# A change to a kernel

A Trainium2 kernel in Tile. Each change is traced through the code before it is run; then its result is given, and at the end why.

## The inputs

From the reference program:

~~~python
D_MODEL = 1024
BATCH = 1
SEQ = 1024
DEPTH = 1
DEC_BATCH = 8
DEC_SEQ = 1
PAST_LEN = 256
PAGE_SIZE = 128
N_HEADS = 16
HEAD_DIM = 64
KV_HEADS = 4
Q_PER_KV = N_HEADS // KV_HEADS
ATTN_SCALE = HEAD_DIM ** -0.5
IDX_HEADS = 8
IDX_DIM = 64
IDX_SCALE = IDX_DIM ** -0.5
IDX_W_SCALE = IDX_HEADS ** -0.5
TOPK_MAX = 256
QBLK = 128
D_SGU = D_MODEL
SGU_GROUPS = 8
SGU_CH = D_SGU // SGU_GROUPS
CHUNK = 128
D_FF = 4 * D_MODEL
PLE_DIM = 256
EPS = 1e-6
IN_SPLITS = (N_HEADS * HEAD_DIM, KV_HEADS * HEAD_DIM, KV_HEADS * HEAD_DIM,
             IDX_HEADS * IDX_DIM, IDX_DIM, IDX_HEADS, D_SGU, D_SGU, D_MODEL, D_MODEL)
IN_WIDTH = sum(IN_SPLITS)
kernel_name = "dsa_gmlp_gated_hybrid_step"
_first_inputs = setup_inputs
_narrow_inputs = setup_inputs
~~~

The reference program's inputs, by name, type and shape:

~~~text
x_prompt: float32 [1, 1024, 1024]
x_sample: float32 [8, 1, 1024]
cache_k: float32 [1, 20, 128, 4, 64]
cache_v: float32 [1, 20, 128, 4, 64]
cache_kidx: float32 [1, 20, 128, 64]
page_table: int32 [8, 2]
p_prompt: float32 [1, 1, 1024, 256]
p_sample: float32 [1, 8, 1, 256]
g_mix: float32 [1, 1024]
w_in: float32 [1, 1024, 6216]
g_q: float32 [1, 64]
g_k: float32 [1, 64]
g_sgu: float32 [1, 1024]
w_s: float32 [1, 8, 128, 128]
b_s: float32 [1, 8, 128]
w_o: float32 [1, 1024, 1024]
g_ffn: float32 [1, 1024]
w_up: float32 [1, 1024, 4096]
w_down: float32 [1, 4096, 1024]
g_ple: float32 [1, 1024]
w_pg: float32 [1, 1024, 1024]
w_p: float32 [1, 256, 1024]
~~~

## The kernel

This version passes the check below. Parts that the changes do not touch are left out, as marked.

~~~python
from contextlib import ExitStack
import concourse.bass as bass
import concourse.tile as tile
from concourse import mybir
from concourse._compat import with_exitstack
from concourse.masks import make_identity
F32 = mybir.dt.float32
F32R = mybir.dt.float32r
I32 = mybir.dt.int32
AF = mybir.ActivationFunctionType
ALU = mybir.AluOpType
PSUM = bass.MemoryType.PSUM
DRAM = bass.MemoryType.DRAM
P = 128
D = 1024
S = 1024
NB = 8
T = S + NB
G = T // 3
KC = D // P
NT = S // P
HQ = 16
HKV = 4
HD = 64
HI = 8
PAST = 256
NPG = 2
LD = PAST + 1
# ... lines 29 to 34 stand in the diff
NSLOT = 37
AHEAD = {"q": -800.0, "k": -800.0, "v": -800.0, "ga": -800.0, "vb": -800.0, "u": -1500.0}
GROUP_NS = 3530.0
TAKEN = -3.2e38
FUTURE = -3.0e38
BETWEEN = -3.1e38
HIDE = -1e30
GROUPS = [(0, G), (G, 2 * G), (2 * G, 3 * G)]
LATE = [(TOPK, TOPK + (T - TOPK) // 2), (TOPK + (T - TOPK) // 2, T)]
class Counted:
    def __init__(self, eng, count):
        self._eng, self._count = eng, count
    def __getattr__(self, name):
        fn = getattr(self._eng, name)
        def call(*args, **kw):
            self._count(name, args, kw)
            return fn(*args, **kw)
        return call
@with_exitstack
def step_kernel(ctx, tc, xT, pT, w_in, w_o, w_up, w_down, w_pg, w_p, gv, gqk, wsT, b_s,
                cache_k, cache_v, cache_ki, pages, yT, kT, kiT, v_nat, vn_nat, vnsT):
    nc = tc.nc
    act, pool, sp = nc.scalar, nc.gpsimd, nc.sync
    clock = {"pe": 0.0, "dve": 0.0, "pump": False}
    def columns(ap):
        n = 1
        for d in ap.shape[1:]:
# ... lines 62 to 69 left out
    def count_dve(name, args, kw):
        out = kw.get("in_values") if name == "match_replace" else kw.get("in_") if name == "max" else None
        if out is None:
# ... lines 73 to 77 left out
    cst = ctx.enter_context(tc.tile_pool(name="cst", bufs=1))
    big = ctx.enter_context(tc.tile_pool(name="slots", bufs=1))
    sml = ctx.enter_context(tc.tile_pool(name="small", bufs=1))
    ps = ctx.enter_context(tc.tile_pool(name="ps", bufs=1, space=PSUM))
    drm = ctx.enter_context(tc.tile_pool(name="drm", bufs=1, space=DRAM))
    ctx.enter_context(tc.manual_schedule())
    def slot(name, shape=(P, T), dt=F32):
        return big.tile(list(shape), dt, name=name, tag="s", bufs=NSLOT)
    def part(name):
        return big.tile([P, G], F32, name=name, tag="part", bufs=3)
    def wide(name, dt=F32):
        return big.tile([P, KC, T], dt, name=name, tag="wide", bufs=1)
    def small(name, shape, dt=F32, bufs=1):
        return sml.tile(list(shape), dt, name=name, tag=name, bufs=bufs)
    def bank(name):
        return ps.tile([P, 512], F32, name=name, tag="mm", bufs=4)
    def bank2(name):
        return ps.tile([P, 1024], F32, name=name, tag="big", bufs=2)
    mm = pe.matmul
    deferred = []
    background = []
    def later(n, fn):
        deferred.append([n, fn])
    def pump(ahead):
        clock["pump"] = True
        while background and clock["dve"] < clock["pe"] + GROUP_NS + ahead:
            try:
                if next(background[0]) is None:
                    break
            except StopIteration:
                background.pop(0)
# ... lines 109 to 111 left out
    def drip():
        if tiny:
            tiny.pop(0)()
    def tick(ahead=None):
        for gen in list(paced):
            if next(gen, None) is None:
                paced.remove(gen)
        due = []
        for d in deferred:
            d[0] -= 1
            if d[0] <= 0:
                due.append(d)
        for d in due:
            deferred.remove(d)
            d[1]()
        while tiny:
            drip()
        if ahead is not None:
            pump(ahead)
    def flush():
        while deferred or tiny:
            while tiny:
                drip()
# ... lines 135 to 145 stand in the diff
        if n < len(plan) and n not in raws:
            src, k, _ = plan[n]
            raws[n] = slot("wraw", [P, k, P])
            sp.dma_start(out=raws[n], in_=src)
    def split_weight(n):
        if n < len(plan) and n not in halves:
            load_weight(n)
            _, k, eng = plan[n]
            hi = slot("whi", [P, k, P], F32R)
            lo = slot("wlo", [P, k, P], F32R)
            act.copy(hi, raws[n])
            eng.tensor_tensor(out=lo, in0=raws[n], in1=hi.bitcast(F32), op=ALU.subtract)
            halves[n] = (hi, lo)
    def weight():
# ... lines 160 to 172 stand in the diff
        n = len(A[0])
        for a, b in groups:
            p = bank("acc")
            for k in range(n):
                for w, x in ((hi, A[0]), (hi, A[1]), (lo, A[0])):
# ... lines 178 to 194 stand in the diff
    def split_scaled(src, hi, lo, g):
        act.activation(hi, src, AF.Copy, scale=g)
        dve.scalar_tensor_tensor(out=lo, in0=src, scalar=g, in1=hi.bitcast(F32),
                                 op0=ALU.mult, op1=ALU.subtract)
    QT = T - 3 * 2 * P
    def token_sums(sq, sel, then, make, wait):
        p = make("hst")
        for j in range(4):
            mm(p[32 * j:32 * j + 32, :QT], sel, sq[:, 2 * P * j:2 * P * j + QT], start=True, stop=True)
        st = part("hss")
        act.copy(st[:, :QT], p[:, :QT])
        def turn():
            t = make("hsp")
            for n in range(2):
                pe.transpose(t[:, n * P:(n + 1) * P], st[:, n * P:(n + 1) * P], ident)
            pe.transpose(t[:NB, 2 * P:3 * P], st[:, 2 * P:QT], ident)
            then(t[:, :2 * P].rearrange("p (s j c) -> p j s c", s=2, j=4), t[:NB, 2 * P + 96:3 * P])
        wait(1, turn)
    def by_pairs(a):
        return a.rearrange("p (j s) -> p j s", s=2)
    def inv_rms(sq, n, name, then, make=bank2, wait=later):
        r = small(name, [P, NT + 1])
        pool.memset(r, 1.0)
        def power(prompt, new):
            dve.tensor_scalar(by_pairs(r[:, :NT]), prompt[:, :, :, 0], 1.0 / n, EPS, op0=ALU.mult, op1=ALU.add)
            dve.tensor_scalar(r[:NB, NT:], new[:, 0:1], 1.0 / n, EPS, op0=ALU.mult, op1=ALU.add)
            pool.tensor_tensor(out=r, in0=r, in1=half[:, :NT + 1], op=ALU.pow)
            then(r)
        token_sums(sq, ones, power, make, wait)
    def along_tokens(r, name):
        R = slot(name)
        p = bank2("rb")
        for t in range(NT):
            pe.transpose(p[:, t * P:(t + 1) * P], r[:, t:t + 1].to_broadcast([P, P]), ident)
        q = bank2("rbd")
        pe.transpose(q[:, :NB], r[:NB, NT:NT + 1].to_broadcast([NB, P]), ident[:NB, :NB])
        act.copy(R[:, :S], p)
        act.copy(R[:, S:], q[:, :NB])
        return R
    def across(out, col):
        n = col.shape[0]
        mm(out, col.to_broadcast([n, 64]), ident[:n, :n], start=True, stop=True)
    FIRST, W1_AT, LAG, IN_AT, WARM = 2, 4, 3, 2, 8
    raws[0] = slot("wraw", [P, KC, P])
    x0s = [slot("x0") for _ in range(KC)]
    sp.dma_start(out=raws[0][:, :FIRST], in_=w_in[0][:, :FIRST])
    gvt = cst.tile([P, 4, KC], F32, name="gvt")
    act.dma_start(out=gvt, in_=gv)
    for a, b in GROUPS:
        sp.dma_start(out=x0s[0][:, a:b], in_=xT[0][:, a:b])
    sp.dma_start(out=x0s[1], in_=xT[1])
    sp.dma_start(out=raws[0][:, FIRST:], in_=w_in[0][:, FIRST:])
    for k in range(2, KC):
        if k == W1_AT:
            load_weight(1)
        sp.dma_start(out=x0s[k], in_=xT[k])
    load_weight(2)
    gqkt = cst.tile([P, 2], F32, name="gqkt")
    sp.dma_start(out=gqkt, in_=gqk)
# ... lines 254 to 259 left out
    pair = cst.tile([P, 32], F32, name="pair")
    pool.memset(pair, 0.0)
    pool.memset(pair[0:64, 0:1], 1.0)
    pool.memset(pair[64:128, 1:2], 1.0)
    warm = bank("warm")
    for _ in range(WARM):
        mm(warm[:, :P], ident, ident, start=True, stop=True)
    halves[0] = slot("whi", [P, KC, P], F32R), slot("wlo", [P, KC, P], F32R)
    def split_first(ks):
        hi, lo = halves[0]
        act.copy(hi[:, ks], raws[0][:, ks])
        dve.tensor_tensor(out=lo[:, ks], in0=raws[0][:, ks], in1=hi[:, ks].bitcast(F32), op=ALU.subtract)
    def square_input(k):
        if k % 2:
            act.activation(x0s[k], x0s[k], AF.Square)
# ... lines 275 to 277 left out
    xh, xl = [], []
    for k in range(KC):
        h, l = slot("xh", dt=F32R), slot("xl", dt=F32R)
        for a, b in GROUPS if k == 0 else [(0, T)]:
            split_scaled(x0s[k][:, a:b], h[:, a:b], l[:, a:b], gvt[:, 0, k:k + 1])
        xh.append(h)
        xl.append(l)
        if k == W1_AT - 1:
            split_weight(1)
        if k:
            square_input(k - 1)
        if k == 1:
            split_first(slice(FIRST, KC))
    square_input(KC - 1)
    split_weight(2)
    accsq = x0s[0]
    for k in range(1, KC):
        dve.tensor_tensor(out=accsq, in0=accsq, in1=x0s[k], op=ALU.add)
    X = (xh, xl)
# ... lines 297 to 302 left out
    qis_all = wide("qis", F32R)
# ... lines 304 to 306 left out
    def split_heads(q, a, b, p, then=None):
        for h in range(2):
            o = 64 * h
            act.copy(q[h][o:o + 64, a:b], p[o:o + 64])
        if then:
            then()
        for h in range(2):
            o, x = 64 * h, 64 - 64 * h
            dve.tensor_tensor(out=q[h][x:x + 64, a:b], in0=p[o:o + 64], in1=q[h][o:o + 64, a:b].bitcast(F32),
                              op=ALU.subtract)
    def index_queries(c, a, b, p):
        split_heads(qis[2 * c:2 * c + 2], a, b, p)
        if b == T:
# ... lines 320 to 322 left out
    def input_norm_along():
        norm["R"] = along_tokens(norm["r"], "R_x")
# ... lines 325 to 329 left out
    def index_keys():
        dve.tensor_tensor(out=kis[0:64, :], in0=kraw[0:64, :], in1=norm["R"][0:64, :], op=ALU.mult)
        sp.dma_start(out=kiT, in_=kis[0:64, :])
# ... lines 333 to 335 left out
        act.copy(kih[0:64, :], kis[0:64, :])
        act.copy(kih[64:128, :], kis[0:64, :])
        dve.tensor_tensor(out=kil[0:64, :], in0=kis[0:64, :], in1=kih[0:64, :].bitcast(F32), op=ALU.subtract)
        act.copy(kil[64:128, :], kil[0:64, :].bitcast(F32))
    def index_weights():
        r2w = norm["r2w"]
        p = bank2("wit")
        for t in range(NT):
            pe.transpose(p[:, t * 64:(t + 1) * 64], kraw[64:128, t * P:(t + 1) * P], ident[64:128, 64:128])
        pe.transpose(p[:NB, 512:576], kraw[64:128, S:T], ident[64:128, 64:128])
        dve.tensor_tensor(out=wi[:, :NT, :], in0=p[:, :512].rearrange("p (t c) -> p t c", c=64)[:, :, :HI],
                          in1=r2w[:, :NT].unsqueeze(2).to_broadcast([P, NT, HI]), op=ALU.mult)
        dve.tensor_tensor(out=wi[:NB, NT, :], in0=p[:NB, 512:512 + HI],
                          in1=r2w[:NB, NT:].to_broadcast([NB, HI]), op=ALU.mult)
    at[0] = 2
    qb = bank2("acc2")
    both = dense_in_step(X, [(halves.pop(0), GROUPS, [bank("acc") for _ in GROUPS]),
                             (halves.pop(1), LATE, [qb[:, :512], qb[:, 512:]])], lag=LAG)
    for a, b, p in both[0]:
        act.copy(kraw[:, a:b], p)
    for a, b, p in both[1]:
        index_queries(0, a, b, p)
    later(IN_AT, input_norm)
    for c in range(1, HI // 2):
        for a, b, p in dense(X, LATE):
# ... lines 361 to 363 left out
    r, R, r2 = norm["r"], norm["R"], norm["r2"]
# ... lines 365 to 374 left out
    def score_tiles(tiles):
        behind = None
        n = 0
        for i in tiles:
            L = (i + 1) * P
            mask[i] = m = mask_tile(i)
            for h in range(HI):
                p = bank2("lg")
                for a in range(0, L, 512):
                    b = min(L, a + 512)
                    mm(p[:, a:b], qis[h][:, i * P:(i + 1) * P], kih[:, a:b], start=True, stop=False)
                    mm(p[:, a:b], qis[h][:, i * P:(i + 1) * P], kil[:, a:b], start=False, stop=True)
                rl = slot("rl", [P, L])
                act.activation(rl, p[:, :L], AF.Relu)
                if behind:
                    behind()
                def behind(m=m, rl=rl, h=h, i=i, L=L):
                    if h == 0:
                        dve.tensor_scalar(m, rl, wi[:, i, h:h + 1], None, op0=ALU.mult)
                    else:
                        dve.scalar_tensor_tensor(out=m, in0=rl, scalar=wi[:, i, h:h + 1], in1=m,
                                                 op0=ALU.mult, op1=ALU.add)
                    if h == HI - 1:
                        pool.affine_select(out=m[:, L - P:], in_=m[:, L - P:], pattern=[[-1, P]],
                                           compare_op=ALU.is_ge, fill=FUTURE, base=0, channel_multiplier=1)
                        scored.add(i)
# ... lines 401 to 413 left out
    def take_tiles(tiles):
        while not all(i in scored for i in tiles):
            yield None
        for _ in range(TOPK // 8):
# ... lines 418 to 423 left out
        for i in tiles:
            dve.tensor_scalar(mask[i], mask[i], BETWEEN, HIDE, op0=ALU.is_gt, op1=ALU.mult)
            done.add(i)
        yield 1
    paced.append(score_tiles(range(2, NT)))
# ... lines 429 to 431 left out
    msgu_d = drm.tile([P, NT, T], F32, name="msgu_d")
    sga_d = drm.tile([P, NT, T], F32, name="sga_d")
    q_d = drm.tile([2, P, KC, S], F32, name="q_d")
    ks_d = drm.tile([HKV // 2, 2, P, S], F32, name="ks_d")
    def head_scale(sq, f, then=None):
        def sums():
            pool.memset(f, 1.0)
            token_sums(sq, pair, factor, bank, later)
        def factor(prompt, new):
            dve.tensor_tensor(out=f[:, :NT].rearrange("p (j s) h -> p j s h", s=2), in0=prompt[:, :, :, :2],
                              in1=by_pairs(r2[:, :NT]).unsqueeze(3).to_broadcast([P, NT // 2, 2, 2]), op=ALU.mult)
# ... lines 443 to 445 left out
        def scale():
# ... lines 447 to 457 left out
    for c in range(KC):
        qs, sq = [slot("qs", dt=F32R) for _ in range(2)], slot("sq")
# ... lines 460 to 466 left out
    def key_block(c, kr, sq):
        f = small("fk", [P, NT + 1, 2], bufs=2)
        def spread():
            fx = slot("fx", [P, NT, 2, 64])
            dve.tensor_copy(fx, f[:, :NT].unsqueeze(3).to_broadcast([P, NT, 2, 64]))
            def finish():
                pb, pd = bank2("kb"), bank("kbd")
# ... lines 474 to 483 left out
                ks = slot("ks")
# ... lines 485 to 497 left out
    for c in range(HKV // 2):
        kr, sq = slot("kr"), slot("sq")
# ... lines 500 to 514 left out
        sp.dma_start(out=v_nat[:S, c * P:(c + 1) * P].rearrange("(n p) c -> p n c", p=P), in_=vt)
# ... lines 516 to 529 left out
    def decode():
        pt = small("pt", [P, NB * NPG], I32)
        sp.dma_start(out=pt, in_=bass.AP(tensor=pages.tensor, offset=pages.offset, ap=[[0, P], [1, NB * NPG]]))
# ... lines 533 to 541 left out
        pool.affine_select(out=sel, in_=sel, pattern=[[-HI, NB], [0, HQ]], compare_op=ALU.is_ge, fill=0.0,
                           base=0, channel_multiplier=1)
        pool.affine_select(out=sel, in_=sel, pattern=[[HI, NB], [0, HQ]], compare_op=ALU.is_ge, fill=0.0,
                           base=HI - 1, channel_multiplier=-1)
        own = small("own", [P, NB])
        pool.memset(own, 1.0)
        pool.affine_select(out=own, in_=own, pattern=[[-HQ, NB]], compare_op=ALU.is_ge, fill=0.0,
                           base=0, channel_multiplier=1)
        pool.affine_select(out=own, in_=own, pattern=[[HQ, NB]], compare_op=ALU.is_ge, fill=0.0,
                           base=HQ - 1, channel_multiplier=-1)
        wd = drm.tile([NB, HI], F32, name="wd")
        sp.dma_start(out=wd, in_=wi[:NB, NT, :])
        wc = small("wc", [NB * HI, 1])
        sp.dma_start(out=wc, in_=wd.rearrange("b (h o) -> (b h) o", o=1))
# ... lines 556 to 612 left out
        for kv in range(HKV):
            if kv % 2:
                yield 1
            for h in range(2):
                o = (kv % 2) * 64
                base = zqs[kv // 2][o:o + 64, 0, 4 * kv + h:4 * kv + h + 1]
# ... lines 619 to 697 left out
        for _ in range(4):
# ... lines 699 to 702 left out
        for kv in range(HKV):
            for h in range(2):
                o = (kv % 2) * 64
                base = pp[o:o + 64, (kv // 2) * P + 4 * kv + h:(kv // 2) * P + 4 * kv + h + 1]
                src = bass.AP(tensor=base.tensor, offset=base.offset, ap=[base.ap[0], [2, 2], [2 * P, 2], [32, 4]])
# ... lines 708 to 718 left out
        sp.dma_start(out=sga_d[:, g, :], in_=sg)
    vacc = slot("vacc")
    vba = wide("vb")
    for g in range(NT):
        vb = vba[:, g, :]
        sq = vacc if g == 0 else slot("sq")
# ... lines 725 to 733 left out
    sp.dma_start(out=wst, in_=wsT)
# ... lines 735 to 737 left out
    sp.dma_start(out=bh, in_=bass.AP(tensor=b_s.tensor, offset=b_s.offset, ap=[[0, P], [1, NT * P]]))
    later(4, lambda: act.activation(bh, bh, AF.Copy, scale=0.5))
    w00 = small("w00", [P, NT])
    sp.dma_start(out=w00, in_=bass.AP(tensor=wsT.tensor, offset=wsT.offset, ap=[[0, P], [P, NT]]))
# ... lines 742 to 745 left out
    def value_norm():
        inv_rms(vacc, D, "r_v", lambda r: (rv.__setitem__(0, r), later(1, more)))
        def more():
            pd = bank2("rvd")
# ... lines 750 to 761 left out
        sp.dma_start(out=vn_nat[:, g * P:(g + 1) * P].rearrange("(n p) c -> p n c", p=P), in_=vn)
# ... lines 763 to 788 left out
    def sgu_u(g):
        us[g] = u = slot("u")
        for a, b, p in dense(X):
            dve.tensor_tensor(out=u[:, a:b], in0=p, in1=R[:, a:b], op=ALU.mult)
            act.activation(u[:, a:b], u[:, a:b], AF.Gelu_apprx_tanh)
            tick(AHEAD["u"])
    def sgu_gate(g, groups=GROUPS, W=None):
        u, mx = us.pop(g), mixed.pop(g)
        for a, b, p in dense(X, groups, W):
            sg = part("sg")
            dve.tensor_tensor(out=sg, in0=p, in1=R[:, a:b], op=ALU.mult)
            act.activation(sg, sg, AF.Tanh, scale=0.5)
            dve.scalar_tensor_tensor(out=mx[:, a:b], in0=sg, scalar=1.0, in1=mx[:, a:b],
                                     op0=ALU.add, op1=ALU.mult)
            tick(AHEAD["u"])
        if groups is GROUPS:
            later(2, lambda: gate_out(g, u, mx))
        return u, mx
    def gate_out(g, u, mx):
        pool.tensor_tensor(out=u, in0=u, in1=mx, op=ALU.mult)
        sp.dma_start(out=msgu_d[:, g, :], in_=u)
# ... lines 810 to 821 left out
    W_last = weight()
    u_last, mx_last = sgu_gate(NT - 1, GROUPS[:NG], W_last)
    while paced:
        tick()
    sp.dma_start(out=vnsT, in_=vnd)
    flush()
    m = wide("m")
    m01 = slot("m01", [P, 2 * P])
    pool.memset(m01, 0.0)
    pool.affine_select(out=m01[:, P:], in_=m01[:, P:], pattern=[[-1, P]], compare_op=ALU.is_ge, fill=HIDE,
                       base=0, channel_multiplier=1)
    mask[1], mask[0] = m01, m01[:, P:]
    engines = {"PE": pe, "ACT": act, "DVE": dve, "Pool": pool, "SP": sp}
    ops = []
    class Op:
        def __init__(self, eng, ns, fn, deps=(), prio=0.0, lag=0.0):
            self.eng = (eng,) if isinstance(eng, str) else eng
            self.ns = ns if isinstance(ns, tuple) else (ns,)
            self.fn, self.prio, self.lag = fn, prio, lag
            self.deps = [d for d in deps if d is not None]
            self.end = None
            self.on = None
            ops.append(self)
        def start(self, n, free):
            t = free[self.eng[n]]
            for d in self.deps:
                t = max(t, d.end + d.lag + (LAT if d.on != self.eng[n] else 0.0 if d.on == "PE" else LAT2))
            return t
    def emit():
        free = dict.fromkeys(engines, 0.0)
        todo = list(ops)
        while todo:
            ready = []
            for o in todo:
                if any(d.end is None for d in o.deps):
                    continue
                e, t, n = min((o.start(n, free) + o.ns[n], o.start(n, free), n) for n in range(len(o.eng)))
                ready.append((t, o.prio, len(ready), o, e, n))
            first = min(r[0] for r in ready)
            best = min((r for r in ready if r[0] <= first + SLACK), key=lambda r: (r[1], r[0]) if SLACK else r[:2])
            t, _, _, o, e, n = best
            o.end, o.on = e, o.eng[n]
            free[o.on] = e
            o.fn(engines[o.on])
            todo.remove(o)
        return max(free.values())
    prev = None
    for a, b in GROUPS[NG:]:
        rest = {}
        def project(eng, k, a, b, rest):
            if k == 0:
                rest["p"] = bank("acc")
            hi, lo = W_last
            for w, x in ((hi, X[0]), (hi, X[1]), (lo, X[0])):
                mm(rest["p"][:, :b - a], w[:, k, :], x[k][:, a:b], start=(k == 0 and w is hi and x is X[0]),
                   stop=(k == KC - 1 and w is lo))
        def scaled(eng, a, b, rest):
            rest["sg"] = part("sg")
            eng.tensor_tensor(out=rest["sg"], in0=rest["p"][:, :b - a], in1=R[:, a:b], op=ALU.mult)
        def gate(eng, rest):
            eng.activation(rest["sg"], rest["sg"], AF.Tanh, scale=0.5)
        def times(eng, a, b, rest):
            eng.scalar_tensor_tensor(out=mx_last[:, a:b], in0=rest["sg"], scalar=1.0, in1=mx_last[:, a:b],
                                     op0=ALU.add, op1=ALU.mult)
        for k in range(KC):
            prev = Op("PE", 441.0, lambda e, k=k, a=a, b=b, rest=rest: project(e, k, a, b, rest), [prev], FILL)
# ... lines 888 to 892 left out
    for c in range(1, HKV):
        keys_ready[c] = Op("SP", 240.0, lambda e, c=c: load_keys(c), [keys_ready[c - 1]], prio=2 * c - 3.5, lag=6000.0)
    taken = {}
    prev = None
    for tiles in pairs:
        rounds = [i for i in tiles if i not in done]
        if rounds:
            gen = takers[tiles]
            for _ in range(left(tiles)):
# ... lines 902 to 909 left out
    def query_ops(i, deps, prio):
        q_ops[i] = [Op("SP", 120.0, lambda e: load_queries(i), deps, prio, lag=3000.0 if deps else 6000.0)]
    def unit_ops(n, i, c):
# ... lines 913 to 924 left out
        ld = Op("SP", 120.0, load, [back3, gated_out if c == HKV - 1 else None], prio, lag=3000.0)
        def scores(eng, hs):
            room = bank2("sc")
            for n, h in enumerate(hs):
                p = env["sc", h] = room[:, 512 * n:] if n else room
                lhs = qsts[i][h % 2][:, 2 * c + h // 2, :]
                for a in range(0, L, 512):
                    b = min(L, a + 512)
                    mm(p[:, a:b], lhs, khd[c][:, a:b], start=True, stop=False)
                    mm(p[:, a:b], lhs, kld[c][:, a:b], start=False, stop=True)
        def masked(eng, h):
# ... lines 936 to 940 left out
            env["p"].append(s)
            eng.tensor_tensor_reduce(out=s, in0=env["sc", h][:, :L], in1=mask[i], scale=1.0, scalar=FUTURE,
                                     op0=ALU.add, op1=ALU.max, accum_out=env["mx"][:, h:h + 1])
# ... lines 944 to 947 left out
        def exponential(eng, h):
            s = env["p"][h]
            sc = s_q[:, 2 * c + h // 2, i, h % 2:h % 2 + 1]
            eng.activation(s, s, AF.Exp, bias=env["mx"][:, 4 + h:5 + h], scale=sc, accum_out=env["sum"][:, h:h + 1])
        exps = []
        some = 2 if L <= 512 else 1
        for h0 in range(0, 4, some):
# ... lines 955 to 958 left out
            s_ops.append(so)
            for h in hs:
                mo = Op("DVE", 1.06 * L + 60, lambda e, h=h: masked(e, h), [so, back3, taken.get(i)], prio)
                bo = Op("DVE", 75.0, lambda e, h=h: bias(e, h), [mo], prio)
                exps.append(Op("ACT", 1.06 * L + 240, lambda e, h=h: exponential(e, h), [bo], prio))
            s_used.append(mo)
        def inverse(eng):
# ... lines 966 to 968 left out
            eng.tensor_copy(env["rx"], rc.unsqueeze(2).to_broadcast([P, 4, 64]))
        iv = Op("DVE", 430.0, inverse, exps + [back2], prio + 0.2)
        def along(eng):
            env["po"] = bank("po")
# ... lines 973 to 981 left out
        def turn(eng, j):
            env["pp", j] = pp = bank("pp")
            for h in range(4):
                eng.transpose(pp[:, h * P:(h + 1) * P], env["p"][h][:, j * P:(j + 1) * P], ident)
        def keep(eng, j):
            env["pt", j] = pt = big.tile([P, 2, 2, P], F32, name="pt", tag="pt", bufs=3)
            src = env["pp", j].rearrange("p (a b t) -> p a b t", a=2, b=2)
            if eng is act:
                eng.copy(pt, src)
            else:
                eng.tensor_copy(pt, src)
        def values(eng, j):
            pt = env["pt", j]
            for h in range(2):
                mm(env["po"][h * 64:(h + 1) * 64, :256], vts[c // 2][:, j, (c % 2) * HD:(c % 2 + 1) * HD],
                   pt[:, :, h, :], start=(j == 0), stop=(j == i))
        for j in range(i + 1):
            to = Op("PE", 430.0, lambda e, j=j: turn(e, j),
                    exps + [t_ops[-1] if t_ops else None, t_used[-2] if len(t_used) >= 2 else None], prio + T_LAST)
            t_ops.append(to)
            ko = Op(("ACT", "DVE"), (500.0, 620.0), lambda e, j=j: keep(e, j),
                    [to, pv_ops[-3] if len(pv_ops) >= 3 else None], prio - 0.5)
            t_used.append(ko)
            pv_ops.append(Op("PE", 460.0, lambda e, j=j: values(e, j),
                             [ko, gt, pv_ops[-1] if pv_ops else None], prio))
        lasts.append(t_ops[-1])
# ... lines 1008 to 1010 left out
        def add(eng):
            eng.tensor_tensor(out=m[:, 2 * c:2 * c + 2, cols], in0=env["g2"], in1=env["ms"], op=ALU.add)
        mg = Op("DVE", 340.0, merge, [pv_ops[-1]], prio - 0.5)
        ends.append(Op("Pool", 700.0, add, [mg], prio))
    for n, (i, c) in enumerate(units):
        if i not in q_ops:
            query_ops(i, [lasts[n - 4]] if n >= 4 else [], n - 8.0)
        unit_ops(n, i, c)
    def new_rows(eng):
        ga, ms = small("gad", [P, KC, NB]), small("msd", [P, KC, NB])
        sp.dma_start(out=ga, in_=sga_d[:, :, S:])
        sp.dma_start(out=ms, in_=msgu_d[:, :, S:])
        eng.tensor_tensor(out=od, in0=od, in1=ga, op=ALU.mult)
        eng.tensor_tensor(out=m[:, :, S:], in0=od, in1=ms, op=ALU.add)
    new = Op("Pool", 500.0, new_rows, [lasts[2], gated_out], 2.0)
    Op("SP", 60.0, lambda e: load_weight(at[0]), [lasts[-8]], 0.0)
    mh, ml = [None] * KC, [None] * KC
    def m_hi(eng, k):
        mh[k] = slot("mh", dt=F32R)
        eng.copy(mh[k], m[:, k, :])
    def m_lo(eng, k):
        ml[k] = slot("ml", dt=F32R)
        eng.tensor_tensor(out=ml[k], in0=m[:, k, :], in1=mh[k].bitcast(F32), op=ALU.subtract)
    sw = Op("ACT", 950.0, lambda e: split_weight(at[0]), [lasts[-5]], len(units) - 5.0, lag=1000.0)
    for k in range(KC):
        done_ = [e for e, (i, c) in zip(ends, units) if c == k // 2] + [new]
# ... lines 1037 to 1065 stand in the diff
            if k == 3:
                inv_rms(self.acc, D, "r_" + self.name, self.keep, wait=lambda n, fn: setattr(self, "turn", fn))
            if k == 4:
                self.turn()
# ... lines 1070 to 1079 stand in the diff
    for k in (6, 7):
# ... lines 1081 to 1133 stand in the diff
            sp.dma_start(out=yT[k], in_=z)
def kernel(x_prompt, x_sample, cache_k, cache_v, cache_kidx, page_table, p_prompt, p_sample, g_mix, w_in,
           g_q, g_k, g_sgu, w_s, b_s, w_o, g_ffn, w_up, w_down, g_ple, w_pg, w_p):
    import numpy as np
    import concourse.bacc as bacc
    from concourse.bass_utils import run_bass_kernel_spmd
    def lay(a):
        return np.ascontiguousarray(np.asarray(a))
    def chunks(w):
        k, m = w.shape
        return lay(w.reshape(k // P, P, m // P, P).transpose(2, 1, 0, 3))
    def feature_major(a, b):
        a = np.concatenate([np.asarray(a).reshape(S, -1), np.asarray(b).reshape(NB, -1)], 0)
        return lay(a.T.reshape(-1, P, T))
    wi_ = np.asarray(w_in)[0]
    edges = np.cumsum([0, 1024, 256, 256, 512, 64, 8, 1024, 1024, 1024, 1024])
    wq, wk, wv, wqi, wki, wwi, wu, wvb, wga, wgb = [wi_[:, a:b] for a, b in zip(edges[:-1], edges[1:])]
    first = np.concatenate([wki, wwi, np.zeros((D, P - HD - HI), wi_.dtype)], 1)
    ugb = [wu[:, :P]]
# ... lines 1153 to 1159 stand in the diff
        "pT": feature_major(p_prompt, p_sample),
# ... lines 1161 to 1167 stand in the diff
        "gqk": lay(np.stack([np.tile(np.asarray(g)[0], 2) for g in (g_q, g_k)], 1)),
        "wsT": lay(np.asarray(w_s)[0].transpose(2, 0, 1)),
        "b_s": lay(np.asarray(b_s)[0]),
        "cache_k": lay(np.asarray(cache_k)[0].reshape(-1, HKV * HD)),
        "cache_v": lay(np.asarray(cache_v)[0].reshape(-1, HKV * HD)),
        "cache_ki": lay(np.asarray(cache_kidx)[0].reshape(-1, HD)),
        "pages": lay(np.asarray(page_table).reshape(1, -1)),
    }
    outs = {
        "yT": (KC, P, T), "kT": (2, P, T), "kiT": (HD, T), "v_nat": (T, HKV * HD), "vn_nat": (S, D),
        "vnsT": (P, NT, NB),
    }
    nc = bacc.Bacc("TRN2", target_bir_lowering=False, num_devices=1)
    args = {n: nc.dram_tensor(n, a.shape, mybir.dt.from_np(a.dtype), kind="ExternalInput").ap()
            for n, a in ins.items()}
    args.update({n: nc.dram_tensor(n, s, F32, kind="ExternalOutput").ap() for n, s in outs.items()})
    with tile.TileContext(nc) as tc:
        step_kernel(tc, **args)
    res = run_bass_kernel_spmd(nc, [ins], core_ids=[0]).results[0]
    def token_major(a):
        return np.asarray(a).reshape(-1, T).T
    y, k, ki, v = token_major(res["yT"]), token_major(res["kT"]), token_major(res["kiT"]), np.asarray(res["v_nat"])
    vn = np.asarray(res["vn_nat"])
    vns = np.asarray(res["vnsT"]).transpose(2, 1, 0)
    return tuple(lay(a) for a in (
        y[:S].reshape(1, S, D), y[S:].reshape(NB, 1, D),
        k[:S].reshape(1, 1, S, HKV, HD), v[:S].reshape(1, 1, S, HKV, HD), ki[:S].reshape(1, 1, S, HD),
        vn.reshape(1, 1, S, D),
        k[S:].reshape(1, NB, 1, HKV, HD), v[S:].reshape(1, NB, 1, HKV, HD), ki[S:].reshape(1, NB, 1, HD),
        vns.reshape(1, NB, 1, D)))
~~~

## The check

Each version is built for the chip and then run in the instruction-level simulator with its race detector on. The run must end, and the outputs must be finite and agree with the reference within bounds. A version can fail by a data race, a semaphore race, a deadlock, NaN or inf, wrong values, a read of memory that it has not written, or a refusal by the build. The simulator fills memory that was never written with NaN and refuses most reads of bytes that still belong to an earlier tile. Tile gives a tile its slot at its first write; tiles of one tag take their slots in the order in which the code first writes them, while other ready work may be reordered; a deadlock over slots is found when the kernel is built.

## Change 1, to the kernel above

~~~diff
--- before.py
+++ after.py
@@ -29,6 +29,9 @@
 TOPK = 256
 TOPK_D = 64
 FFB = 8
+TH = T // 2
+TQ = T // 4
+DOWN = [FFB - 1] + list(range(FFB - 1))
 EPS = 1e-6
 NG, FILL = 2, 3.0
 LAT, LAT2, SLACK, S_FIRST, T_LAST = 180.0, 60.0, 0.0, 1.5, 0.1
@@ -135,11 +138,10 @@
             tick()
     plan = [(w_in[c], KC, pool if c > 1 else dve) for c in range(w_in.shape[0])]
     plan += [(w_o[c], KC, dve) for c in range(KC)]
-    for f in range(FFB):
-        plan += [(w_up[4 * f + c], KC, dve) for c in range(4)]
-        plan += [(w_down[f, c], 8, dve) for c in range(4)]
-    for c in range(KC):
-        plan += [(w_p[c], 2, dve), (w_pg[c], KC, dve)]
+    plan += [(w_up[4 * f + c], KC, dve) for f in range(FFB) for c in (0, 2, 1, 3)]
+    at_pg = len(plan)
+    plan += [(w_pg[c], KC, dve) for c in range(KC)]
+    pauses = (w_in.shape[0], at_pg)
     raws, halves = {}, {}
     at = [0]
     def load_weight(n):
@@ -160,13 +162,10 @@
         n = at[0]
         at[0] += 1
         split_weight(n)
-        if n + 1 != w_in.shape[0]:
+        if n + 1 not in pauses:
             split_weight(n + 1)
-        if not n + 1 <= w_in.shape[0] <= n + 2:
-            load_weight(n + 2)
-        if n + 1 < len(plan) and plan[n + 1][1] < KC:
-            split_weight(n + 2)
-            load_weight(n + 3)
+            if n + 2 not in pauses:
+                load_weight(n + 2)
         return halves.pop(n)
     def dense(A, groups=GROUPS, W=None, base=0):
         hi, lo = W or weight()
@@ -178,17 +177,18 @@
                     mm(p[:, :b - a], w[:, base + k, :], x[k][:, a:b],
                        start=(k == 0 and w is hi and x is A[0]), stop=(k == n - 1 and w is lo))
             yield a, b, p[:, :b - a]
-    def dense_in_step(A, jobs, hook=None, lag=0):
+    def dense_in_step(A, jobs, hook=None, lag=0, ks=range(KC)):
         n = len(A[0])
         for step in range(n + lag * (len(jobs) - 1)):
             for j, ((hi, lo), groups, outs) in enumerate(jobs):
-                k = step - lag * j
-                if not 0 <= k < n:
+                at_ = step - lag * j
+                if not 0 <= at_ < n:
                     continue
+                k = ks[at_]
                 for w, x in ((hi, A[0]), (hi, A[1]), (lo, A[0])):
                     for (a, b), p in zip(groups, outs):
                         mm(p[:, :b - a], w[:, k, :], x[k][:, a:b],
-                           start=(k == 0 and w is hi and x is A[0]), stop=(k == n - 1 and w is lo))
+                           start=(at_ == 0 and w is hi and x is A[0]), stop=(at_ == n - 1 and w is lo))
             if hook:
                 hook(step)
         return [[(a, b, p[:, :b - a]) for (a, b), p in zip(groups, outs)] for _, groups, outs in jobs]
@@ -1037,29 +1037,32 @@
         hi = Op("ACT", 960.0, lambda e, k=k: m_hi(e, k), done_ + [sw], len(units) - 4.0 + k // 2 + 1.5)
         Op("DVE", 1150.0, lambda e, k=k: m_lo(e, k), [hi], len(units) - 4.0 + k // 2 + 1.5)
     emit()
+    x1_d = drm.tile([P, KC, T], F32, name="x1_d")
     W0 = weight()
     x1a = wide("x1")
     x1 = [x1a[:, k, :] for k in range(KC)]
     for k in range(KC):
         sp.dma_start(out=x1[k], in_=xT[k])
-    def in_step(A, hook=None, W=None):
-        return dense_in_step(A, [(W or weight(), GROUPS, [bank("acc") for _ in GROUPS])], hook)[0]
+    def in_step(A, hook=None, W=None, ks=range(KC)):
+        return dense_in_step(A, [(W or weight(), GROUPS, [bank("acc") for _ in GROUPS])], hook, ks=ks)[0]
     class Norm:
-        def __init__(self, gi, name):
-            self.gi, self.name = gi, name
+        def __init__(self, gi, name, x):
+            self.gi, self.name, self.x = gi, name, x
             self.hi, self.lo = [None] * KC, [None] * KC
             self.acc = slot("acc")
+            self.n = 0
         def square(self, k):
-            if k == 0:
-                act.activation(self.acc, x1[k], AF.Square)
+            self.n += 1
+            if self.n == 1:
+                act.activation(self.acc, self.x[k], AF.Square)
             else:
                 sq = slot("sq")
-                act.activation(sq, x1[k], AF.Square)
-                eng = dve if k == KC - 1 else pool
+                act.activation(sq, self.x[k], AF.Square)
+                eng = dve if self.n == KC else pool
                 eng.tensor_tensor(out=self.acc, in0=self.acc, in1=sq, op=ALU.add)
         def split(self, k):
             self.hi[k], self.lo[k] = slot("nh", dt=F32R), slot("nl", dt=F32R)
-            split_scaled(x1[k], self.hi[k], self.lo[k], gvt[:, self.gi, k:k + 1])
+            split_scaled(self.x[k], self.hi[k], self.lo[k], gvt[:, self.gi, k:k + 1])
         def keep(self, r):
             self.r = r
         def hook(self, k):
@@ -1070,10 +1073,11 @@
             if k == KC - 1:
                 self.R = along_tokens(self.r, "R_" + self.name)
     M = (mh, ml)
-    n1 = Norm(2, "1")
+    n1 = Norm(2, "1", x1)
     for k in range(KC):
         for a, b, p in (dense(M) if k else in_step(M, W=W0)):
             dve.tensor_tensor(out=x1[k][:, a:b], in0=p, in1=x1[k][:, a:b], op=ALU.add)
+        sp.dma_start(out=x1_d[:, k, :], in_=x1[k])
         if k < 6:
             n1.square(k)
             n1.split(k)
@@ -1081,53 +1085,239 @@
         n1.split(k)
         n1.square(k)
     X1 = (n1.hi, n1.lo)
-    ph, pl = [], []
+    h_d = drm.tile([FFB - 1, 7, 2, P, 2, TH], F32, name="h_d")
+    e_d = drm.tile([P, KC, T], F32, name="e_d")
+    hw = wide("hw")
+    own_ops = {}
+    pieces = []
+    def operands(f, j, row):
+        b11, b12 = hw[:, row, :TH], hw[:, row, TH:]
+        b21, b22 = hw[:, row + 1, :TH], hw[:, row + 1, TH:]
+        t1, t2 = hw[:, row + 2, :TH], hw[:, row + 2, TH:]
+        t3, t4 = hw[:, row + 3, :TH], hw[:, row + 3, TH:]
+        def less(out, x, y):
+            return lambda: dve.tensor_tensor(out=out, in0=x, in1=y, op=ALU.subtract)
+        def keep(i, src):
+            def piece():
+                op = slot("hop", [P, 2, TH], F32R)
+                act.copy(op[:, 0], src)
+                dve.tensor_tensor(out=op[:, 1], in0=src, in1=op[:, 0].bitcast(F32), op=ALU.subtract)
+                if f == DOWN[0]:
+                    own_ops[i, j] = op
+                else:
+                    sp.dma_start(out=h_d[f, i, :, :, j, :].rearrange("h p t -> p h t"), in_=op.bitcast(F32))
+            return piece
+        return [keep(0, b11), less(t1, b12, b11), keep(1, t1), keep(2, b21), keep(3, b22), less(t3, b22, b12),
+                keep(4, t3), less(t2, b22, t1), keep(5, t2), less(t4, b21, t2), keep(6, t4)]
+    for f in range(FFB):
+        for j in range(2):
+            row = 4 * j
+            for q, c in enumerate((j, j + 2)):
+                h = hw[:, row + q, :]
+                for a, b, p in (dense(X1) if f + j + q else in_step(X1, n1.hook)):
+                    z = part("z")
+                    act.activation(z, p, AF.Relu)
+                    pool.tensor_tensor(out=h[:, a:b], in0=z, in1=z, op=ALU.mult)
+                    for _ in range(2):
+                        if pieces:
+                            pieces.pop(0)()
+            while pieces:
+                pieces.pop(0)()
+            pieces = operands(f, j, row)
+    R2 = n1.R
+    pool.tensor_tensor(out=R2, in0=R2, in1=R2, op=ALU.mult)
+    def embed(g, between=None):
+        ph, pl = [], []
+        for k in range(2):
+            e = slot("pe")
+            sp.dma_start(out=e, in_=pT[k])
+            h, l = slot("ph", dt=F32R), slot("pl", dt=F32R)
+            act.copy(h, e)
+            dve.tensor_tensor(out=l, in0=e, in1=h.bitcast(F32), op=ALU.subtract)
+            ph.append(h)
+            pl.append(l)
+        raw = slot("pwraw", [P, 4, 2, P])
+        hi, lo = slot("pwhi", [P, 4, 2, P], F32R), slot("pwlo", [P, 4, 2, P], F32R)
+        sp.dma_start(out=raw, in_=w_p[4 * g:4 * g + 4].rearrange("c p k m -> p c k m"))
+        act.copy(hi, raw)
+        dve.tensor_tensor(out=lo, in0=raw, in1=hi.bitcast(F32), op=ALU.subtract)
+        def project():
+            for n in range(4):
+                e = slot("e")
+                for a, b, p in dense((ph, pl), W=(hi[:, n], lo[:, n])):
+                    act.activation(e[:, a:b], p, AF.Copy, scale=0.5)
+                sp.dma_start(out=e_d[:, 4 * g + n, :], in_=e)
+        return project
+    steps = [(f, o) for f in DOWN for o in range(4)]
+    draw, dhalf, ds = {}, {}, {}
+    def down_load(n):
+        if n < len(steps):
+            f, o = steps[n]
+            draw[n] = slot("draw", [P, 4, 2, P])
+            sp.dma_start(out=draw[n], in_=w_down[f, o])
+    def down_sums(n):
+        if n < len(steps):
+            w = draw[n]
+            a11, a12, a22, a21 = (w[:, q] for q in range(4))
+            ds[n] = s_ = slot("ds", [P, 4, 2, P])
+            pool.tensor_tensor(out=s_[:, 0], in0=a21, in1=a22, op=ALU.add)
+            pool.tensor_tensor(out=s_[:, 1], in0=s_[:, 0], in1=a11, op=ALU.subtract)
+            pool.tensor_tensor(out=s_[:, 2], in0=a11, in1=a21, op=ALU.subtract)
+            pool.tensor_tensor(out=s_[:, 3], in0=a12, in1=s_[:, 1], op=ALU.subtract)
+    def down_hi(n, part_):
+        if n < len(steps):
+            src = ds[n] if part_ else draw[n][:, :3]
+            k = 4 if part_ else 3
+            hi = slot("dhi", [P, k, 2, P], F32R)
+            act.copy(hi, src)
+            dhalf[n, part_] = [hi, None]
+    def down_lo(n, part_):
+        if n < len(steps):
+            src = ds.pop(n) if part_ else draw[n][:, :3]
+            k = 4 if part_ else 3
+            hi = dhalf[n, part_][0]
+            lo = slot("dlo", [P, k, 2, P], F32R)
+            dve.tensor_tensor(out=lo, in0=src, in1=hi.bitcast(F32), op=ALU.subtract)
+            dhalf[n, part_][1] = lo
+    ops = {DOWN[0]: own_ops}
+    def load_op(f, i):
+        if f is None:
+            return
+        hl = [slot("hop", [P, 2, TH], F32R) for _ in range(2)]
+        for h in range(2):
+            sp.dma_start(out=hl[h].bitcast(F32), in_=h_d[f, i, h])
+        d = ops.setdefault(f, {})
+        for j in range(2):
+            d[i, j] = (hl[0][:, j], hl[1][:, j])
+    def right(f, i, j):
+        op = ops[f][i, j]
+        return op if isinstance(op, tuple) else (op[:, 0], op[:, 1])
+    class Pair:
+        def __init__(self, name, one):
+            self.one = one
+            if one:
+                t = bank2(name)
+                self.at = [t[:, 512 * s:512 * s + TQ] for s in range(2)]
+                self.all = t.rearrange("p (s c) -> p s c", s=2)[:, :, :TQ]
+            else:
+                self.at = [bank(name)[:, :TQ] for _ in range(2)]
+        def to(self, out, first):
+            views = [(out.rearrange("p (s c) -> p s c", s=2), self.all)] if self.one else \
+                [(out[:, TQ * s:TQ * s + TQ], self.at[s]) for s in range(2)]
+            for o, p in views:
+                if first:
+                    act.copy(o, p)
+                else:
+                    dve.tensor_tensor(out=o, in0=p, in1=o, op=ALU.add)
+    def product(n, f, i, w, pair, start):
+        hi, lo = dhalf[n, w[0]]
+        hi, lo = hi[:, w[1]], lo[:, w[1]]
+        for j in range(2):
+            xh, xl = right(f, i, j)
+            for l, x in ((hi, xh), (hi, xl), (lo, xh)):
+                for s in range(2):
+                    mm(pair.at[s], l[:, j, :], x[:, TQ * s:TQ * s + TQ],
+                       start=(start and j == 0 and l is hi and x is xh),
+                       stop=(j == 1 and l is lo), skip_group_check=not start)
+    A11, A12, A22 = (0, 0), (0, 1), (0, 2)
+    S1, S2, S3, S4 = (1, 0), (1, 1), (1, 2), (1, 3)
+    down_load(0)
+    down_load(1)
+    first_embed = embed(0)
+    down_sums(0)
+    for part_ in range(2):
+        down_hi(0, part_)
+        down_lo(0, part_)
+    first_embed()
+    while pieces:
+        pieces.pop(0)()
+    acc = wide("acc")
+    u2s = [slot("u2", [P, 2, TH]) for _ in range(2)]
     n2 = None
-    for f in range(FFB):
-        hh, hl = [], []
-        for c in range(4):
-            h, l = slot("hh", dt=F32R), slot("hl", dt=F32R)
-            hh.append(h)
-            hl.append(l)
-            for a, b, p in (dense(X1) if f + c else in_step(X1, n1.hook)):
-                z = part("z")
-                dve.tensor_tensor(out=z, in0=p, in1=n1.R[:, a:b], op=ALU.mult)
-                dve.scalar_tensor_tensor(out=z, in0=z, scalar=0.0, in1=z, op0=ALU.max, op1=ALU.mult)
-                act.copy(h[:, a:b], z)
-                pool.tensor_tensor(out=l[:, a:b], in0=z, in1=h[:, a:b].bitcast(F32), op=ALU.subtract)
-        last = f == FFB - 1
+    for n, (f, o) in enumerate(steps):
+        down_load(n + 2)
+        first, last = f == DOWN[0], f == DOWN[-1]
+        follows = None if last else DOWN[DOWN.index(f) + 1]
+        c11, d12 = acc[:, 2 * o, :TH], acc[:, 2 * o, TH:]
+        c21, c22 = acc[:, 2 * o + 1, :TH], acc[:, 2 * o + 1, TH:]
+        u2 = u2s[o // 2][:, o % 2]
+        if o == 1:
+            for i in range(2):
+                load_op(follows, i)
+        if last and o == 0:
+            n2 = Norm(3, "2", [acc[:, 2 * (k % 4) + k // 4, :] for k in range(KC)])
         if last:
-            n2 = Norm(3, "2")
-            for k in range(2):
-                e = slot("pe")
-                sp.dma_start(out=e, in_=pT[k])
-                h, l = slot("ph", dt=F32R), slot("pl", dt=F32R)
-                act.copy(h, e)
-                dve.tensor_tensor(out=l, in0=e, in1=h.bitcast(F32), op=ALU.subtract)
-                ph.append(h)
-                pl.append(l)
-        for o in range(4):
-            W = weight()
-            for oo in range(2):
-                k = 2 * o + oo
-                for a, b, p in dense((hh, hl), W=W, base=4 * oo):
-                    dve.tensor_tensor(out=x1[k][:, a:b], in0=p, in1=x1[k][:, a:b], op=ALU.add)
-                if last:
-                    n2.split(k)
-                    n2.square(k)
+            xr = [slot("xr") for _ in range(2)]
+            for h in range(2):
+                sp.dma_start(out=xr[h], in_=x1_d[:, o + 4 * h, :])
+        def free(i):
+            if o == 3 and i > 1:
+                load_op(follows, i)
+        a = Pair("pa", True)
+        product(n, f, 0, A11, a, True)
+        a.to(u2, first)
+        d = Pair("pd", True)
+        product(n, f, 1, S1, d, True)
+        d.to(c22, first)
+        down_sums(n + 1)
+        down_hi(n + 1, 0)
+        product(n, f, 2, A12, a, False)
+        a.to(c11, first)
+        free(2)
+        product(n, f, 3, S4, d, False)
+        d.to(d12, first)
+        free(3)
+        down_lo(n + 1, 0)
+        down_hi(n + 1, 1)
+        c = Pair("pc", False)
+        product(n, f, 4, S3, c, True)
+        c.to(c22, False)
+        free(4)
+        b = Pair("pb", False)
+        product(n, f, 5, S2, b, True)
+        b.to(u2, False)
+        free(5)
+        down_lo(n + 1, 1)
+        product(n, f, 6, A22, c, False)
+        c.to(c21, first)
+        free(6)
+        dhalf.pop((n, 0))
+        dhalf.pop((n, 1))
+        draw.pop(n)
+        if o == 3:
+            ops.pop(f)
+        if last:
+            dve.tensor_tensor(out=d12, in0=d12, in1=u2, op=ALU.add)
+            both = acc[:, 2 * o + 1, :].rearrange("p (s c) -> p s c", s=2)
+            dve.tensor_tensor(out=both, in0=both, in1=u2.unsqueeze(1).to_broadcast([P, 2, TH]), op=ALU.add)
+            for h in range(2):
+                k = o + 4 * h
+                x = n2.x[k]
+                dve.tensor_tensor(out=x, in0=x, in1=R2, op=ALU.mult)
+                (pool if o < 3 else dve).tensor_tensor(out=x, in0=x, in1=xr[h], op=ALU.add)
+                n2.square(k)
+            for k in ((), (0, 4), (1, 5), ())[o]:
+                n2.split(k)
+    last_embed = embed(1)
+    load_weight(at_pg)
+    load_weight(at_pg + 1)
+    for k in (2, 6, 3, 7):
+        n2.split(k)
+    split_weight(at_pg)
+    last_embed()
     X2 = (n2.hi, n2.lo)
+    x2 = n2.x
     for k in range(KC):
         e = slot("e")
-        for a, b, p in dense((ph, pl)):
-            act.activation(e[:, a:b], p, AF.Copy, scale=0.5)
+        sp.dma_start(out=e, in_=e_d[:, k, :])
         z = slot("y")
-        for a, b, p in (dense(X2) if k else in_step(X2, n2.hook)):
+        for a, b, p in (dense(X2) if k else in_step(X2, n2.hook, ks=[0, 4, 1, 5, 2, 6, 3, 7])):
             dve.tensor_tensor(out=z[:, a:b], in0=p, in1=n2.R[:, a:b], op=ALU.mult)
             act.activation(z[:, a:b], z[:, a:b], AF.Tanh, scale=0.5)
             dve.scalar_tensor_tensor(out=z[:, a:b], in0=z[:, a:b], scalar=1.0, in1=e[:, a:b],
                                      op0=ALU.add, op1=ALU.mult)
             eng = dve if k == KC - 1 else pool
-            eng.tensor_tensor(out=z[:, a:b], in0=z[:, a:b], in1=x1[k][:, a:b], op=ALU.add)
+            eng.tensor_tensor(out=z[:, a:b], in0=z[:, a:b], in1=x2[k][:, a:b], op=ALU.add)
             if k == KC - 1:
                 sp.dma_start(out=yT[k][:, a:b], in_=z[:, a:b])
         if k < KC - 1:
@@ -1153,7 +1343,8 @@
     for g in range(NT):
         ugb += [wu[:, (g + 1) * P:(g + 2) * P]] * (g + 1 < NT) + [wgb[:, g * P:(g + 1) * P]]
     w_in_t = chunks(np.concatenate([first, wqi, wq, wk, wv, wga, wvb] + ugb, 1))
-    wd = np.asarray(w_down)[0].reshape(FFB, 4, P, 4, 2, P).transpose(0, 3, 2, 4, 1, 5)
+    wd = np.asarray(w_down)[0].reshape(FFB, 2, 2, P, 2, 4, P).transpose(0, 5, 3, 4, 1, 2, 6)
+    wd = np.stack([wd[:, :, :, a, b] for a, b in ((0, 0), (0, 1), (1, 1), (1, 0))], 3)
     gvec = np.stack([np.asarray(g)[0].reshape(KC, P) for g in (g_mix, g_sgu, g_ffn, g_ple)], 0)
     ins = {
         "xT": feature_major(x_prompt, x_sample),
@@ -1161,7 +1352,7 @@
         "w_in": w_in_t,
         "w_o": chunks(np.asarray(w_o)[0]),
         "w_up": chunks(np.asarray(w_up)[0]),
-        "w_down": lay(wd.reshape(FFB, 4, P, 8, P)),
+        "w_down": lay(wd),
         "w_pg": chunks(np.asarray(w_pg)[0]),
         "w_p": chunks(np.asarray(w_p)[0]),
         "gv": lay(gvec.transpose(2, 0, 1)),
~~~

### Trace

1. The diff, hunk by hunk.
 - Constants: `TH`=516, `TQ`=258, `DOWN`=[7,0,...,6].
 - `plan`: `w_up` in order (0,2,1,3), then `w_pg`; `w_down` and `w_p` leave. `pauses` replaces the special cases in `weight`.
 - `dense_in_step`: a chunk order `ks`.
 - New DRAM tiles `x1_d`, `h_d`, `e_d`. `Norm` takes `x` and counts squares.
 - Up projection writes unnormalised relu² to wide tile `hw`, and `operands` makes seven right operands per f, j.
 - Down projection becomes seven products over PSUM tags "big" and "mm", summed in wide `acc` and slots `u2`.
 - Final part reads `e_d` and `x2`. Host side: `w_down` is re-laid.

2. `weight`. Old code at n+1 = `w_in.shape[0]` did neither split nor load; at n+2 it split only. New nesting gives the same. At n+1 = `at_pg` nothing is prefetched; later `load_weight(at_pg)`, `load_weight(at_pg + 1)` and `split_weight(at_pg)` fill in, and `weight()` continues. The `w_up` order (0,2,1,3) matches the loop j=0: c=0,2; j=1: c=1,3. Closed.

3. Weight layout. `reshape(FFB, 2, 2, P, 2, 4, P)` has axes f, b, j, k, a, o, m. The transpose gives f, o, k, a, b, j, m. The indexing takes (f,o,k,j,m), and the stack at axis 3 gives [f,o,P,4,2,P] in order A11, A12, A22, A21. `down_sums` unpacks `a11, a12, a22, a21`: same order. Contraction chunk is 2b+j, as in `enumerate((j, j + 2))`; output chunk is 4a+o, as in `k = o + 4 * h`.

4. Is the algebra right? S1=A21+A22, S2=S1-A11, S3=A11-A21, S4=A12-S2. Right side: t1=B12-B11, t3=B22-B12, t2=B22-t1, t4=B21-t2.
 - u2 = A11·B11 + S2·t2.
 - c11 = A11·B11 + A12·B21, correct.
 - d12 = S1·t1 + S4·B22, plus u2: expands to A11·B12 + A12·B22.
 - c21 = S3·t3 + A22·t4, plus u2: the Winograd C21, with the sign of t4 absorbing the subtraction.
 - c22 = S1·t1 + S3·t3, plus u2: C22.
 The last-block lines add u2 to `d12` and to both halves of row 2o+1. This agrees.

5. Normalisation. Old: relu(pR)·pR = R²·relu(p)². New: relu(p)² goes through the linear map, then `x` is multiplied by `R2` (R·R, along tokens) and `xr` is added. `n1.R` is set in the hook at k=7 of `in_step(X1, n1.hook)`, before `R2 = n1.R`. Cancellation in fp32 with hi/lo splits grows rounding by a small factor; values stay finite.

6. `hw` rows. For j, rows 4j and 4j+1 hold the blocks, 4j+2 and 4j+3 hold t1..t4; j=1 ends at row 7. Could a piece read a row that is being overwritten? Pieces of (f,1) read rows 4-7 while (f+1,0) writes rows 0,1; `while pieces` empties them before the next list. Pieces of (f,0) run during (f,1). There are 11 pieces against 12 pops. Each t is written before its `keep`. Closed.

7. Wide tag, one buffer. `x1` is last read by `n1.split`, `n1.square` and the DMA to `x1_d`, all earlier than the first write of `hw`. `hw` is last read by pieces flushed before `acc = wide("acc")`. The later reads of x1 are gone: `xr` comes from `x1_d`, and the end uses `x2`. No cycle.

8. Slots, 37 of 4128 bytes. `[P, 2, TH]` is 1032 words = 4128 bytes, `[P, 4, 2, P]` 4096: the size does not grow. Live counts:
 - f=7, j=1: X1 16, R 1, own 7, weights 4, raw 1: 29.
 - After the up phase: R2 1, own 7, draws 2, ph/pl 4, pw 2 to 3, then ds and four halves: about 21. X1 is already past its last read.
 - Middle step: R2 1, operands 14, u2 2, next operands 4, halves of n 4, halves of n+1 4, draws 2, ds 1: 32.
 - o=3: `free(i)` allocates two after product i ended the use of two, and operands 0 and 1 have been used: no growth.
 - n=30: R2 1, operands 14, u2 2, halves 8, draw 1, ds 1, xr 2, norm acc 1, split pairs 4: 34. Its end: halves 4, splits 8, sq 1, xr 2, acc 1, R2 1, u2 2, operands 14: 33.
 - n=31: 31. Afterwards the operands go; splits 16, acc 1, ph/pl 4, pw 2, weights 3, e 1: 27.
 All are at most 34. The M phase adds only a DMA out of x1. No slot deadlock.

9. Operands through DRAM. `h_d[f, i, :, :, j, :]` as p h t takes `op` [P,2,TH] with hi at h=0. `load_op` reads `h_d[f, i, h]`, [P,2,TH] with j second, and takes `hl[0][:, j]` as hi and `hl[1][:, j]` as lo. f is 0..6 there, and f=7 uses `own_ops`. Loads: i=0,1 at o=1 and 2..6 at o=3, so all seven before the next block. The Trainium skill's DMA page orders dependent DMAs only by a completion semaphore; these are tile accesses, for which Tile generates the waits.

10. PSUM. `a` and `d` take both two-bank tiles, `c` and `b` two "mm" banks each: eight banks. Each half `512 * s` plus 258 columns lies in its own bank. Does the second product into `a`, issued with start False, add? The Trainium skill (PSUM) says a matmul without `first_mm` adds where the bit is set and that ScalarE reads and writes do not change bits; product 0 started and wrote the same columns of the same banks, and nothing else starts there. The start flag is met once per s, at j=0 with hi and xh. `last_mm` has no effect on the chip. A synchronised read mid-group is allowed by the same page. The flag `skip_group_check=not start` covers the reopened group; its handling is not visible. The interleaved c and b groups are in separate banks.

11. First reads. c22 is first written by `d.to(c22, first)` before `c.to(c22, False)`; u2 by `a.to` before `b.to(u2, False)`; c11, d12 and c21 are copies when first. `acc` regions are all written in f=7. `ds`, `dhalf` and `draw` for n+1 are ready: loads run two ahead and guards stop at 32. Closed.

12. Norm 2. Row 2(k%4)+k//4 for k=o+4h is 2o+h, correct. Splits: 0,4 at o=1, 1,5 at o=2, then 2,6,3,7, each after its final add. Squares reach n=8 at o=3. `ks=[0,4,1,5,2,6,3,7]` with `at_` gives start at the first and stop at the last.

13. Engine legality and names. Pool touches only SBUF (z, draws, hw, x); VectorE adds have one PSUM input. Loaded F32R operands are written through `bitcast(F32)` with values already rounded; whether the builder objects is not visible, and the load lines of `q_d` are left out. `ops` is rebound after `emit()` has run, and `pair` is only a parameter of `product`, so the constant survives. `embed`: `hi[:, n]` is [P,2,P] and `dense` uses k=0,1; `e_d` rows 0..3 and 4..7 are all written before the last loop reads them.

14. Weighing. No fault was met. The riskiest new access is the continued accumulation in `a`, `d` and `c` after a read, closed by the bits that `product(..., True)` sets in the same banks; next is the slot peak of 34 out of 37. What remains is the handling of the reopened groups and the builder's view of the DMA-filled F32R operands. The forecast is a pass.

Verdict before the run: it passes the check (chance of passing: 85 in 100).

### Result

The version passed the check. It also gave the right result on a Trainium2 chip.

## Why change 1 passed

A near version deadlocked:

~~~text
DeadlockException: Deadlock detected!
Tile dhi_17498 (needed by I-17499, InstTensorCopy from kernel.py::1172) is waiting for a slot of tag 's' of pool 'slots' (bufs=37); all of that tag's slots are held by R_1_10304, acc_17168, dhi_17361, dlo_17389, draw_17322, ds_17493, hop_16795, hop_16796, hop_16799, hop_16800, hop_17081, hop_17082, hop_17098, hop_17099, hop_17122, hop_17123, hop_17142, hop_17143, hop_17162, hop_17163, nh_17308, nh_17315, nh_17445, nh_17454, nl_17309, nl_17316, nl_17446, nl_17455, ph_17171, ph_17177, pl_17172, pl_17178, pwhi_17182, pwlo_17183, u2_13749, xr_17461, xr_17462.
[cut]
~~~

From that version to this one:

~~~diff
--- before.py
+++ after.py
@@ -1247,5 +1247,4 @@
         if last and o == 0:
             n2 = Norm(3, "2", [acc[:, 2 * (k % 4) + k // 4, :] for k in range(KC)])
-            last_embed = embed(1)
         if last:
             xr = [slot("xr") for _ in range(2)]
@@ -1297,9 +1296,12 @@
                 dve.tensor_tensor(out=x, in0=x, in1=R2, op=ALU.mult)
                 (pool if o < 3 else dve).tensor_tensor(out=x, in0=x, in1=xr[h], op=ALU.add)
+                n2.square(k)
+            for k in ((), (0, 4), (1, 5), ())[o]:
                 n2.split(k)
-                n2.square(k)
-            if o == 2:
-                load_weight(at_pg)
-                load_weight(at_pg + 1)
+    last_embed = embed(1)
+    load_weight(at_pg)
+    load_weight(at_pg + 1)
+    for k in (2, 6, 3, 7):
+        n2.split(k)
     split_weight(at_pg)
     last_embed()
~~~

The tight place here is tag `s` in the last down block, where `NSLOT = 37`. The near version called `last_embed = embed(1)` at the block's first step. Its `ph`, `pl`, `pwhi` and `pwlo` (six slots) stay held until `last_embed()` runs after all the products. It also split two chunks at every step, so the list shows four `nh` and four `nl`.

The waiting tile `dhi_17498` follows `ds_17493`, and two steps' splits are already listed, so the request is `down_hi(n + 1, 0)` at o == 2. On VectorE `down_lo(n + 1, 0)` reads that tile, and behind it stand `c.to(c22, False)` and the operations that lead to the additions that free `xr`. The 14 `hop` slots are needed by the last step's products, which themselves need that `dhi`. Nothing can therefore free a slot: this is Tile's build-time deadlock over slots, as the check's text and the message state it.

The passing version has `for k in ((), (0, 4), (1, 5), ())[o]:`, so only chunks 0 and 4 are split by then (four slots fewer), and it calls `embed(1)` after the loop (six fewer). Of the 37 listed holders, 27 remain at that request. The late splits `for k in (2, 6, 3, 7):` come once the products no longer need the operands and halves.

The trace in hindsight. Step 8 decided it: the slot count, 34 at its peak against 37. Its n=30 row recounts to 34 but is one too high: it allows two `u2`, while `u2s[o // 2]` has its last use of the first tile at o == 1, and the message lists one. Its end row recounts to 33, with the same `u2` too many. One item in step 8 is incomplete: "own 7" after the up phase leaves out the seven `hop` tiles of j=1, 14 in all once `pieces` is emptied; still well below 37. The weighing ranked the slot peak second, behind the PSUM groups, while the near run shows it was the closest risk. The pass settles the two doubts of steps 10 and 13: `skip_group_check` with reopened groups, and F32R operands filled by DMA. The message lists one `dhi`/`dlo` pair where the step uses two. This fits the code: products 1, 3, 4 and 5, the only readers of the second pair, do not wait for the missing `dhi`, while product 6 needs the first pair and waits for `c.to(c22, False)`, which stands behind `down_lo(n + 1, 0)`.

To carry over. When a prefetch or operand split is placed inside a loop whose tiles share one slot tag, count the holders at the loop's fullest request, including every tile whose last reader comes after the loop.
